# A change to a kernel

A Trainium2 kernel in raw Bass for eight cores. Each change is traced through the code before it is run; then its result is given, and at the end why.

## The inputs

From the reference program:

~~~python
D_MODEL = 2048
BATCH = 2
SEQ = 4096
DEPTH = 1
MIX_WIDTH = D_MODEL
A_WIDTH = MIX_WIDTH // 2
B_WIDTH = MIX_WIDTH - A_WIDTH
CHUNK = 128
A_HEAD_DIM = 128
A_HEADS = A_WIDTH // A_HEAD_DIM
POOL_WINDOWS = (2, 4, 8, 16)
B_GROUPS = len(POOL_WINDOWS)
B_GROUP_DIM = B_WIDTH // B_GROUPS
IN_WIDTH = 2 * A_WIDTH + B_WIDTH
D_FF = 4 * D_MODEL
EPS = 1e-6
kernel_name = "hybrid_sgu_pool_block"
def setup_inputs(seed: int = 0) -> dict:
    key = jax.random.key(seed)
    ks = jax.random.split(key, 16)
    f32 = jnp.float32
    x = jax.random.normal(ks[0], (BATCH, SEQ, D_MODEL), f32)
    g_mix = 1.0 + 0.05 * jax.random.normal(ks[1], (DEPTH, D_MODEL), f32)
    w_in = jax.random.normal(ks[2], (DEPTH, D_MODEL, IN_WIDTH), f32) * D_MODEL ** -0.5
    g_v = 1.0 + 0.05 * jax.random.normal(ks[3], (DEPTH, A_WIDTH), f32)
    w_s = jax.random.normal(ks[4], (DEPTH, A_HEADS, CHUNK, CHUNK), f32) * (0.5 * CHUNK ** -0.5)
    b_s = 1.0 + 0.1 * jax.random.normal(ks[5], (DEPTH, A_HEADS, CHUNK), f32)
    w_pool = jax.random.normal(ks[6], (DEPTH, B_GROUPS, B_GROUP_DIM, B_GROUP_DIM), f32) * B_GROUP_DIM ** -0.5
    pool_scale = 0.5 + 0.1 * jax.random.normal(ks[7], (DEPTH, B_WIDTH), f32)
    w_out = jax.random.normal(ks[8], (DEPTH, MIX_WIDTH, D_MODEL), f32) * MIX_WIDTH ** -0.5
    g_ffn = 1.0 + 0.05 * jax.random.normal(ks[9], (DEPTH, D_MODEL), f32)
    w_up = jax.random.normal(ks[10], (DEPTH, D_MODEL, D_FF), f32) * D_MODEL ** -0.5
    w_down = jax.random.normal(ks[11], (DEPTH, D_FF, D_MODEL), f32) * D_FF ** -0.5
    g_final = 1.0 + 0.05 * jax.random.normal(ks[12], (D_MODEL,), f32)
    return {"x": x, "g_mix": g_mix, "w_in": w_in, "g_v": g_v, "w_s": w_s,
            "b_s": b_s, "w_pool": w_pool, "pool_scale": pool_scale,
            "w_out": w_out, "g_ffn": g_ffn, "w_up": w_up, "w_down": w_down,
            "g_final": g_final}
~~~

## The kernel

This version passes the check below. Parts that the changes do not touch are left out, as marked.

~~~python
from contextlib import ExitStack
import numpy as np
import concourse.bass as bass
import concourse.mybir as mybir
from concourse.bass_utils import run_bass_kernel_spmd
F32 = mybir.dt.float32
BF16 = mybir.dt.bfloat16
AF = mybir.ActivationFunctionType
ALU = mybir.AluOpType
AX = mybir.AxisListType
NCORES = 8
D = 2048
TOK = 1024
SEQ = 4096
KC = 16
HALO = 16
ZL = TOK + HALO
DFF = 8192
EPS = 1e-6
# ... lines 20 to 26 stand in the diff
TL = 896
NRES = 6
SQ_DIRECT = KC - 2
X1_DIRECT = KC - 4
NOUT = 6
FIRST_KS = 10
NPLAIN = 3
STAT_K = 6
HALVES = ((0, 512), (512, 1024))
class Event:
    def __init__(self, sem, step, table, counting):
        self.sem, self.step, self.table, self.counting, self.now = sem, step, table, counting, 0
    def inc(self, *key):
        assert not self.counting or key not in self.table, key
        self.now += self.step
        self.table[key] = self.now
        return self.step
    def at(self, *key):
        return 1 if self.counting else self.table[key]
# ... lines 46 to 49 left out
def build_once(tables, counting):
    nc = bass.Bass("TRN2", target_bir_lowering=False, dynamic_dma_scratch_size=4096)
    stack = ExitStack()
    def event(name, step=1):
        return Event(stack.enter_context(nc.semaphore("s_" + name)), step, tables.setdefault(name, {}), counting)
    def landing(name):
        return event("dma_" + name, 16)
    def dram_in(name, shape):
        return nc.dram_tensor(name, list(shape), F32, kind="ExternalInput").ap()
    xT_d = dram_in("xT", [128 * KC * TOK])
    xh_d = dram_in("xh", [128, KC, HALO])
    def weight_in(name, ntiles):
        return dram_in(name, [ntiles, 128, KC * 128]).rearrange("n p (k c) -> p n k c", c=128)
    w_zc_d = dram_in("w_zc", [128 * KC * ZA * 128])
    w_zb_d = dram_in("w_zb", [ZA, 128, KS * 128])
    w_zd_d = dram_in("w_zd", [ZA, 128, (KC - KS) * 128])
    w_in_d = weight_in("w_in", 18)
    w_out_d = weight_in("w_out", 4)
    w_op_d = dram_in("w_op", [NOUT, 128, 2 * KC * 128])
    w_up_d = dram_in("w_up", [DFF // 256, 128, 2 * KC * 128])
    w_down_d = dram_in("w_down", [NFB * 8, 128, 2 * KC * 128])
    wsT_d = dram_in("wsT", [128, 8, 128])
    mask_d = dram_in("mask", [128, 8, 128])
    wpool_d = dram_in("wpool", [128, 4, 2, 256])
# ... lines 74 to 80 stand in the diff
        k1 = PIECES[PIECES.index(k0) + 1]
        return src[128 * width * k0:128 * width * k1].rearrange("(p k c) -> p k c", p=128, k=k1 - k0)
    def piece_of(k):
        return max(p for p in PIECES if p <= k)
    def whole(src):
        return src.rearrange("p (n k c) -> p n k c", n=2, c=128)
    def quarters(src):
        return src.rearrange("p (u k c) -> p u k c", u=4, c=128)
    def KD(k):
        return (k % 2) * 8 + k // 2
    def out_block(i, k0, nk):
        t0, t1 = PASSES[i]
        return out_d[:, KC * t0 + k0 * (t1 - t0):KC * t0 + (k0 + nk) * (t1 - t0)]
    B0 = 4224
    X0 = B0
    H0 = X0 + 66048
    S0 = H0 + 32768
    R0 = S0 + 32768
    A0 = R0 + 2 * 14336
    C0 = A0 + 24576
    cur = [C0]
    def sb(name, shape, dt, off):
        return nc.alloc_sbuf_tensor_at(name, list(shape), dt, offset=off)
    def calloc(name, shape, dt, nbytes):
        off = cur[0]
# ... lines 106 to 112 stand in the diff
    xr_mid = sb("xr_mid", [128, 8, TOK], F32, X0 + 16384)
    wx = sb("wx", [128, 2, KC, 128], BF16, X0 + 16384 + 6 * 4096)
    xr_h = sb("xr_h", [128, 8, TOK], F32, H0)
    hT = sb("hT", [128, KC, TOK], BF16, H0)
    vh = sb("vh", [128, 8, TOK], BF16, S0)
    vf = sb("vf", [128, 2, TOK], F32, S0 + 16384)
    sqv = sb("sqv", [128, 1024], F32, S0 + 24576)
    mtmp = sb("mtmp", [128, 2, 512], F32, S0 + 28672)
    h2T = sb("h2T", [128, KC, TOK], BF16, S0)
    hu_a = sb("hu_a", [128, 12, TOK], BF16, A0)
    hu_b = sb("hu_b", [128, 2, TOK], BF16, C0 + 4096)
    ringP = sb("ringP", [128, 4, KC, 128], BF16, X0 + 49664)
    ftmp0 = sb("ftmp0", [128, 3, 512], F32, X0 + 49664 + 8192)
# ... lines 126 to 128 left out
    rsr = sb("rsr", [1, TOK], F32, S0 + 16384)
    rs_hi = sb("rs_hi", [1, TOK], BF16, S0 + 20480)
    rs_lo = sb("rs_lo", [1, TOK], BF16, S0 + 22528)
    rs_lo2 = sb("rs_lo2", [1, TOK], BF16, S0 + 24576)
# ... lines 133 to 135 left out
    wstb = sb("wstb", [128, ZA, KS * 128], F32, R0 + 3 * 8192)
    wstd = sb("wstd", [128, ZA, (KC - KS) * 128], F32, S0)
    ringall = sb("ringall", [128, 2 * NSLOT, KC, 128], BF16, R0)
# ... lines 139 to 147 left out
    zpart = [sb("zpart%d" % i, [128, TOK], F32, C0 + 4096 * i) for i in range(2)]
    sqf = sb("sqf", [128, TOK], F32, C0)
    bs_t = calloc("bs_t", [128, 1024], F32, 4096)
    rstd_bc = calloc("rstd_bc", [128, TOK], F32, 4096)
    hx = sb("hx", [128, 3, 8, 512], BF16, cur[0])
    hx_end = cur[0] + 24704
    sqacc = sb("sqacc", [128, TOK], F32, cur[0])
    wpool = calloc("wpool", [128, 4, 2, 256], BF16, 4096)
    sq_end = [sb("sq_end%d" % i, [128, TOK], BF16, cur[0] + 2048 * i) for i in range(2)]
    wsT = calloc("wsT", [128, 8, 128], BF16, 2048)
    maskt = calloc("maskt", [128, 8, 128], BF16, 2048)
    sqr = calloc("sqr", [128, 2, TOK], BF16, 4096)
    xst_off = cur[0]
    xstage = [calloc("xstage%d" % i, [128, TOK], F32, 4160) for i in range(2)]
    tmpA = sb("tmpA", [128, ZL], F32, xst_off)
    xL = sb("xL", [128, D], F32, xst_off)
    zpart.append(sb("zpart2", [128, TOK], F32, xst_off))
    tmpB = sb("tmpB", [128, ZL], F32, xst_off + 4160)
    sqp = [sb("sqp%d" % i, [128, TOK], F32, xst_off + 4160 * i) for i in range(2)]
    sq_mid = [sb("sq_mid%d" % i, [128, TOK], BF16, xst_off + 4160 * i) for i in range(2)]
# ... lines 168 to 170 left out
    vecs = calloc("vecs", [128, 56], F32, 224)
    invc = calloc("invc", [128, 4, 16], F32, 256)
    xh = calloc("xh", [128, KC, HALO], F32, 1024)
# ... lines 174 to 186 left out
    GA, GB = (0, 1, 2), (3, 4, 5)
    def gain(g, k):
        return vecs[:, g + k:g + k + 1]
# ... lines 190 to 201 left out
    def slab2(n):
        return ringall[:, 2 * home(n):2 * home(n) + 2, :, :]
# ... lines 204 to 207 left out
    def job_banks(j):
        return 2 * (j % 3), 2 * (j % 3) + 1
    J_U, J_V, J_POOL, J_OUT, J_UP = 4, (12, 13, 14, 15, 18, 21, 24, 27), (16, 19, 22, 25), 28, 44
# ... lines 211 to 251 left out
        return dst[:, c, KD(k), :]
    def sq_slot(n, T):
        return sqr[:, n // 2, (n % 2) * 512:(n % 2) * 512 + T]
    BLOCKS = ((0, 4), (4, 2), (6, 4), (10, 4), (14, 2))
    OUTS = ((), (4, 8), (12,), (), ())
    LASTP = len(PASSES) - 1
    def w_cols(m0, n, k):
        dst, c = last_place(m0)
        return dst[:, c:c + n, KD(k), :]
    def xl_cols(m0, n):
        return xL[:, 128 * m0:128 * (m0 + n)]
    XL_TURNS = [(ga, gb, m0, n) for ga in range(4) for gb in range(4) for m0, n in ((0, 4), (4, 8), (12, 4))]
# ... lines 264 to 270 stand in the diff
    xr_in = [landing("xr%d" % i) for i in range(NOUT)]
    xs_in = [landing("xs%d" % i) for i in range(2)]
    outer_in = [landing("outer%d" % i) for i in range(2)]
# ... lines 274 to 283 stand in the diff
    halo_mm, halo_out, rs_split, col_mm, col_out = event("halo_mm"), event("halo_out"), event("rs_split"), event("col_mm"), event("col_out")
    pool_out = event("pool_out")
    u_mm, u_mul, u_gelu = event("u_mm"), event("u_mul"), event("u_gelu")
    ws_masked = event("ws_masked")
    v_mm, v_gelu, v_sq, v_mean, v_rs, v_norm = event("v_mm"), event("v_gelu"), event("v_sq"), event("v_mean"), event("v_rs"), event("v_norm")
    pm_mm, pm_s, pm_v = event("pm_mm"), event("pm_s"), event("pm_v")
    mix_mm, mix_add, mix_mul = event("mix_mm"), event("mix_add"), event("mix_mul")
    wo_mm, x1_out, h2_out, x1_sq, x1_acc, x1_hilo, x1_stat = (event("wo_mm"), event("x1_out"), event("h2_out"), event("x1_sq"), event("x1_acc"),
                                                             event("x1_hilo"), event("x1_stat"))
    up_mm, up_mul, up_sq, r2_ln, r2 = event("up_mm"), event("up_mul"), event("up_sq"), event("r2_ln"), event("r2")
    table_in, h_norm, h_sum, mx_sum = event("table_in"), event("h_norm"), event("h_sum"), event("mx_sum")
    w_sum, prod, copied, copy_sum, relu_s, act_s, comb, act_v, act_sum = (event("w_sum"), event("prod"), event("copied"), event("copy_sum"),
                                                                         event("relu_s"), event("act_s"), event("comb"), event("act_v"), event("act_sum"))
    t_mm, t_add, t_sq, t_acc, t_hilo, t_stat, t_ln, t_rstd, t_gain, t_out = (event("t_mm"), event("t_add"), event("t_sq"), event("t_acc"), event("t_hilo"),
                                                                            event("t_stat"), event("t_ln"), event("t_rstd"), event("t_gain"), event("t_out"))
    xl_turn, xl_mm, xl_add, xl_sq, xl_gain, xl_part, xl_ln, xl_rstd, xl_v, xl_s = (
        event("xl_turn"), event("xl_mm"), event("xl_add"), event("xl_sq"), event("xl_gain"), event("xl_part"), event("xl_ln"), event("xl_rstd"),
        event("xl_v"), event("xl_s"))
    def tensor_program(pe):
        def stat_x(k):
            if k % 2 == 0:
                pe.wait_ge(sq_v.sem, sq_v.at(k))
            else:
                pe.wait_ge(sq_s.sem, sq_s.at(k))
            pe.matmul(ps[:, 6, :], ones[:, :], sqr[:, k % 2, 0:512], start=(k == 0), stop=(k == KC - 1))
            pe.matmul(ps[:, 7, :], ones[:, :], sqr[:, k % 2, 512:1024], start=(k == 0), stop=(k == KC - 1)).then_inc(stat.sem, stat.inc(k))
        def wait_chunk(k):
            pe.wait_ge(w_cast.sem, w_cast.at(piece_of(k)))
            if k % 2 == 0:
# ... lines 313 to 319 stand in the diff
        for k in range(KS):
# ... lines 321 to 341 stand in the diff
                pe.wait_ge(ln_done.sem, ln_done.at(1))
# ... lines 343 to 350 stand in the diff
                pe.matmul(ps[:, b0, :], w(k), rhs(k)[:, 0:512], start=(k == 0), stop=(k == KC - 1))
                ins = pe.matmul(ps[:, b1, :], w(k), rhs(k)[:, 512:1024], start=(k == 0), stop=(k == KC - 1))
                if k == KC - 1:
                    last = ins
                if between is not None:
                    between(k)
            return last
        def halo_share(m0, m1, k):
            per = m1 - m0
            for i in range(per * k, per * k + per):
                m, c = m0 + i // KC, i % KC
                ins = pe.matmul(ps[:, 7, m * HALO:(m + 1) * HALO], ringall[:, m, c, :], hh[:, c, :], start=(c == 0), stop=(c == KC - 1))
            if k == KC - 1:
                ins.then_inc(halo_mm.sem, halo_mm.inc(m1 - 1))
        pe.wait_ge(z6_in.sem, z6_in.at())
        pe.wait_ge(z_out.sem, z_out.at(5, 1))
        pe.wait_ge(halo_sq.sem, halo_sq.at())
        pe.wait_ge(halo_h.sem, halo_h.at())
        pe.wait_ge(z_out.sem, z_out.at("sum", 0, 1))
        def beside_z6(k):
            ins = pe.matmul(ps[:, 6, 0:HALO], ones[:, :], sqh[:, k, :], start=(k == 0), stop=(k == KC - 1))
# ... lines 372 to 378 stand in the diff
                pe.wait_ge(halo_ln.sem, halo_ln.at())
            if k >= 8:
                i = k - 8
                for t in (rs_hi, rs_lo, rs_lo2):
                    ins = pe.matmul(ps[:, 6, i:i + 1], t[0:1, i * 128:(i + 1) * 128], ones[0:1, 0:1], start=(i == 0 and t is rs_hi), stop=(i == 7 and t is rs_lo2))
            if k == KC - 1:
# ... lines 385 to 391 stand in the diff
            if m % 2 == 0:
                pe.wait_ge(slot_in[home(n)].sem, slot_in[home(n)].at(n))
            if m == 0:
                pe.wait_ge(z_out.sem, z_out.at("sum", 2, 1))
            elif m < 3:
                pe.wait_ge(z_out.sem, z_out.at(5 + m, 1))
            else:
                pe.wait_ge(u_mul.sem, u_mul.at(m - 3, 1))
            proj(J_U + m, lambda k: slab(n, m % 2, k), lambda k: hT[:, k, :],
                 (lambda k: halo_share(6, 8, k)) if m == 0 else None).then_inc(u_mm.sem, u_mm.inc(m))
        def mixing(i):
            pe.wait_ge(v_norm.sem, v_norm.at(i))
# ... lines 404 to 415 left out
        for i in range(8):
# ... lines 417 to 420 left out
            b0, b1 = job_banks(J_V[i])
            for k in range(KC):
                lhsT = hT[:, k, i * 128:(i + 1) * 128]
                pe.matmul(ps[:, b0, :], lhsT, ringall[:, 6:10, k, :], start=(k == 0), stop=(k == KC - 1))
                ins = pe.matmul(ps[:, b1, :], lhsT, ringall[:, 0:4, k, :], start=(k == 0), stop=(k == KC - 1))
            ins.then_inc(v_mm.sem, v_mm.inc(i))
            if 3 <= i <= 6:
                g = i - 3
                if g == 0:
                    pe.wait_ge(cstp_in.sem, cstp_in.at("wpool"))
                pe.wait_ge(pool_out.sem, pool_out.at(2 * g + 1))
                for mmi in range(2):
# ... lines 433 to 437 left out
                    b0, b1 = job_banks(J_POOL[g] + mmi)
                    for kc in range(2):
                        lhsT = wpool[:, g, kc, mmi * 128:(mmi + 1) * 128]
# ... lines 441 to 447 left out
        def out_mm(m, ks, halves):
            banks = job_banks(J_OUT + m)
            for k in ks:
                for half in halves:
                    c0, c1 = HALVES[half]
                    ins = pe.matmul(ps[:, banks[half], :], wo_w(m, k), MIX(k)[:, c0:c1], start=(k == 8), stop=(k == 7))
# ... lines 454 to 474 left out
        def product(q, unit, bank, rhs, first, ks=range(8)):
            for p in ks:
                ins = pe.matmul(ps[:, bank, :], wslot[q % 2][:, unit, p, :], rhs(p), start=(first and p == 0), stop=(p == 7), skip_group_check=not first)
# ... lines 478 to 489 left out
        def fresh_pair(q, R):
            x, y, z, v = pair_banks(q)
            fb = PAIRS[q][1]
            first = ((3, 0, z, "z"), (4, 3, y, "y"), (1, 4, x, "x"), (6, 5, v, "v"))
            for n, unit, bank, name in first:
                wait_bank(q, name, bank)
            pe.wait_ge(w_sum.sem, w_sum.at(q, "all"))
            for ps_ in ([[p] for p in range(8)] if q == NOUT else [range(7), [7]]):
# ... lines 498 to 501 left out
                for n, unit, bank, name in first:
# ... lines 503 to 541 left out
        for f in range(2 * NPLAIN):
# ... lines 543 to 551 left out
            b0, b1 = job_banks(J_UP + f)
# ... lines 553 to 583 left out
        for i, (t0, t1) in enumerate(PASSES):
            for m in range(KC):
# ... lines 586 to 596 left out
                for k in range(FB):
# ... lines 598 to 603 left out
                    ins = pe.matmul(ps[:, t % 6, 0:t1 - t0], down_w(m, k), MIX(k)[:, t0:t1], start=(k == 0), stop=(k == FB - 1))
# ... lines 605 to 608 left out
            elif i == 1:
                pe.wait_ge(comb.sem, comb.at(NPAIR - 1, "z"))
            else:
                pe.wait_ge(t_ln.sem, t_ln.at(i - 2))
            tail_sum(i, [0, 1], True, False).then_inc(t_stat.sem, t_stat.inc(i, "acc"))
            pe.wait_ge(t_sq.sem, t_sq.at(i, KC - 2))
            tail_sum(i, [2], False, False).then_inc(t_stat.sem, t_stat.inc(i, "direct"))
        for j, (m0, n) in enumerate(BLOCKS):
            t = len(PASSES) * KC + j
            pe.wait_ge(t_add.sem, t_add.at(t - 6))
            for k in range(FB):
                if j == 0 and k == FIRST_KS:
                    end_sum(LASTP)
# ... lines 622 to 631 stand in the diff
                act.activation(out=hT[:, k, :], in_=xf[:, k, :], func=AF.Copy, scale=gain(G_MIX, k)).then_inc(h_s.sem, h_s.inc(k))
            else:
                if k >= 2:
                    act.wait_ge(stat.sem, stat.at(k - 2))
                act.activation(out=sqr[:, 1, :], in_=xf[:, k, :], func=AF.Square).then_inc(sq_s.sem, sq_s.inc(k))
# ... lines 637 to 643 stand in the diff
        act.wait_ge(const_set.sem, const_set.at("eps"))
        act.wait_ge(stat.sem, stat.at(KC - 1))
        for half, (c0, c1) in enumerate(HALVES):
            act.activation(out=rstd_bc[:, c0:c1], in_=ps[:, 6 + half, :], func=AF.Ln, bias=EPSB, scale=1.0 / D).then_inc(ln_done.sem, ln_done.inc(half))
        for half, (c0, c1) in enumerate(HALVES):
            act.wait_ge(ln_done.sem, ln_done.at(half))
            act.activation(out=rstd_bc[:, c0:c1], in_=rstd_bc[:, c0:c1], func=AF.Exp, scale=-0.5).then_inc(rstd.sem, rstd.inc(half))
        act.wait_ge(halo_stat.sem, halo_stat.at())
        act.activation(out=rstd_h[:, :], in_=ps[:, 6, 0:HALO], func=AF.Ln, bias=EPSB, scale=1.0 / D).then_inc(halo_ln.sem, halo_ln.inc())
        act.wait_ge(halo_ln.sem, halo_ln.at())
        act.activation(out=rstd_h[:, :], in_=rstd_h[:, :], func=AF.Exp, scale=-0.5).then_inc(halo_rstd.sem, halo_rstd.inc())
        act.wait_ge(col_mm.sem, col_mm.at())
        act.activation(out=rstd_col[:, :], in_=ps[:, 6, 0:8], func=AF.Copy).then_inc(col_out.sem, col_out.inc())
# ... lines 657 to 661 left out
        for i in range(8):
# ... lines 663 to 666 left out
            for hb in range(2):
                act.activation(out=vf[:, s, 512 * hb:512 * hb + 512], in_=ps[:, job_banks(J_V[i])[hb], :], func=AF.Gelu_apprx_tanh,
                               scale=rstd_col[:, i:i + 1]).then_inc(v_gelu.sem, v_gelu.inc(i, hb))
            if 3 <= i <= 6:
                g = i - 3
                act.wait_ge(pm_mm.sem, pm_mm.at(g))
                for mmi in range(2):
                    c = 2 * g + mmi
                    act.activation(out=pooled[:, c, 0:512], in_=ps[:, job_banks(J_POOL[g] + mmi)[0], :], func=AF.Copy,
# ... lines 676 to 680 left out
        def square_x1(m, c0=0, c1=TOK):
# ... lines 682 to 684 left out
        def halve_h(m, c0=0, c1=TOK):
# ... lines 686 to 774 left out
        def end_root(i):
            t0, t1 = PASSES[i]
            act.wait_ge(t_stat.sem, t_stat.at(i, "all"))
            act.activation(out=rstd_bc[:, t0:t1], in_=ps[:, 6 + i % 2, 0:t1 - t0], func=AF.Ln, bias=EPSB, scale=1.0 / D).then_inc(t_ln.sem, t_ln.inc(i))
            act.wait_ge(t_ln.sem, t_ln.at(i))
            act.activation(out=rstd_bc[:, t0:t1], in_=rstd_bc[:, t0:t1], func=AF.Exp, scale=-0.5).then_inc(t_rstd.sem, t_rstd.inc(i))
        for i, (t0, t1) in enumerate(PASSES):
            T = t1 - t0
            for m in range(KC):
# ... lines 784 to 786 left out
                if m == 0:
                    dst = sqacc[:, t0:t1]
# ... lines 789 to 798 left out
                act.activation(out=dst, in_=XR(m)[:, t0:t1], func=AF.Square).then_inc(t_sq.sem, t_sq.inc(i, m))
                if i == LASTP:
                    act.activation(out=XR(m)[:, t0:t1], in_=XR(m)[:, t0:t1], func=AF.Copy, scale=gain(G_FIN, m)).then_inc(t_gain.sem, t_gain.inc(m))
# ... lines 802 to 818 left out
    def vector_program(dve):
        dve.memset(ones[:, :], 1.0).then_inc(const_set.sem, const_set.inc("ones"))
        dve.memset(epst[:, :], EPS).then_inc(const_set.sem, const_set.inc("eps"))
        dve.memset(mhalf[:, :], -0.5).then_inc(const_set.sem, const_set.inc("mhalf"))
        def cast_chunk(k):
            k1 = PIECES[PIECES.index(k) + 1]
            m0 = 0 if k < KS else ZA
            dve.wait_ge(wc_in[k].sem, wc_in[k].at())
            dve.tensor_copy(out=ringall[:, m0:m0 + ZA, k:k1, :].rearrange("p n k c -> p k n c"),
                            in_=wstc[:, k:k1, :].rearrange("p k (n c) -> p k n c", n=ZA)).then_inc(w_cast.sem, w_cast.inc(k))
        def chunk(k):
            if k in wc_in:
                cast_chunk(k)
                dve.wait_ge(x_in[k].sem, x_in[k].at())
            if k % 2 == 0:
                if k >= 2:
                    dve.wait_ge(stat.sem, stat.at(k - 2))
# ... lines 836 to 853 stand in the diff
        for j in range(ZA):
# ... lines 855 to 861 stand in the diff
        dve.tensor_tensor(out=sqh[:, :, :], in0=xh[:, :, :], in1=xh[:, :, :], op=ALU.mult).then_inc(halo_sq.sem, halo_sq.inc())
# ... lines 863 to 869 stand in the diff
                    dve.wait_ge(za_s.sem, za_s.at(m))
                dve.tensor_tensor(out=dst, in0=ps[:, banks[half], :], in1=zpart[m][:, c0:c1], op=ALU.add).then_inc(z_out.sem, z_out.inc("sum", m, half))
                dve.wait_ge(z_out.sem, z_out.at("sum", m, half))
                dve.tensor_tensor(out=dst, in0=dst, in1=rstd_bc[:, c0:c1], op=ALU.mult).then_inc(z_out.sem, z_out.inc(m, half))
        def pooling(c):
            g = c // 2
            win = 2 << g
            E = zE[:, c, :]
            dve.wait_ge(halo_out.sem, halo_out.at(5 if c < 6 else 7))
            dve.tensor_tensor(out=tmpA[:, 1:ZL], in0=E[:, 1:ZL], in1=E[:, 0:ZL - 1], op=ALU.add).then_inc(pool_out.sem, pool_out.inc("add", c, 2))
            dve.wait_ge(pool_out.sem, pool_out.at("add", c, 2))
            src, dst = tmpA, tmpB
# ... lines 882 to 886 left out
                src, dst = dst, src
                sh *= 2
            dve.scalar_tensor_tensor(out=pooled[:, c, :], in0=src[:, HALO:ZL], scalar=1.0 / win, in1=E[:, HALO:ZL], op0=ALU.mult, op1=ALU.subtract)
            if c == 0:
                dve.wait_ge(halo_in.sem, halo_in.at("invc"))
            dve.tensor_tensor(out=ptmp[:, :], in0=src[:, HALO:2 * HALO], in1=invc[:, g, :], op=ALU.mult).then_inc(pool_out.sem, pool_out.inc("edge", c))
            dve.wait_ge(pool_out.sem, pool_out.at("edge", c))
            dve.tensor_tensor(out=pooled[:, c, 0:HALO], in0=ptmp[:, :], in1=E[:, HALO:2 * HALO], op=ALU.subtract).then_inc(pool_out.sem, pool_out.inc(c))
        def halo_evac(lo, hi):
            n = hi - lo
            dve.wait_ge(halo_mm.sem, halo_mm.at(hi - 1))
            dve.wait_ge(halo_rstd.sem, halo_rstd.at())
# ... lines 899 to 905 stand in the diff
            pooling(m - 6)
        for m in range(8):
            dve.wait_ge(u_mm.sem, u_mm.at(m))
            for half, (c0, c1) in enumerate(HALVES):
                if m > 0:
                    dve.wait_ge(u_gelu.sem, u_gelu.at(m - 1, half))
                dve.tensor_tensor(out=mtmp[:, half, :], in0=ps[:, job_banks(J_U + m)[half], :], in1=rstd_bc[:, c0:c1],
                                  op=ALU.mult).then_inc(u_mul.sem, u_mul.inc(m, half))
            if m < 6:
                pooling(2 + m)
        dve.wait_ge(cstp_in.sem, cstp_in.at("wpool"))
        dve.tensor_tensor(out=wsT[:, :, :], in0=wsT[:, :, :], in1=maskt[:, :, :], op=ALU.mult).then_inc(ws_masked.sem, ws_masked.inc())
        dve.wait_ge(cst_in.sem, cst_in.at("bs"))
# ... lines 919 to 926 left out
        for i in range(8):
            s = i % 2
            if 3 <= i <= 6:
                g = i - 3
                dve.wait_ge(pm_mm.sem, pm_mm.at(g))
                for mmi in range(2):
                    c = 2 * g + mmi
                    dve.tensor_scalar(out=pooled[:, c, 512:1024], in0=ps[:, job_banks(J_POOL[g] + mmi)[1], :], scalar1=gain(PSC, c), scalar2=None,
# ... lines 935 to 942 left out
        def x1_half(m, half):
# ... lines 944 to 947 left out
            dve.tensor_tensor(out=XR(m)[:, c0:c1], in0=ps[:, job_banks(J_OUT + m)[half], :], in1=(xstage[m] if m < 2 else XR(m))[:, c0:c1], op=ALU.add).then_inc(x1_out.sem, x1_out.inc(m, half))
# ... lines 949 to 1060 left out
        def plain_out(f):
            dve.wait_ge(up_mm.sem, up_mm.at(f))
            for half, (c0, c1) in enumerate(HALVES):
                if f > 0:
                    dve.wait_ge(up_sq.sem, up_sq.at(f - 1, half))
                dve.scalar_tensor_tensor(out=rtmp[:, half, :], in0=ps[:, job_banks(J_UP + f)[half], :], scalar=0.0, in1=rstd_bc[:, c0:c1],
# ... lines 1067 to 1133 left out
        def final_group(k0):
            t0, t1 = PASSES[LASTP]
            T = t1 - t0
            tiles = xr_mid[:, k0 - 4:k0, t0:t1] if 4 <= k0 < 12 else xr_h[:, k0 if k0 < 4 else k0 - 8:k0 + 4 if k0 < 4 else k0 - 4, t0:t1]
            dve.wait_ge(t_gain.sem, t_gain.at(k0 + 3))
            dve.tensor_tensor(out=tiles, in0=tiles, in1=rstd_bc[:, t0:t1].unsqueeze(1).broadcast_to([128, 4, T]), op=ALU.mult).then_inc(t_out.sem, t_out.inc(LASTP, k0))
        for i, (t0, t1) in enumerate(PASSES):
            T = t1 - t0
            for m in range(KC):
                t = i * KC + m
                dve.wait_ge(t_mm.sem, t_mm.at(t))
                dve.tensor_tensor(out=XR(m)[:, t0:t1], in0=XR(m)[:, t0:t1], in1=ps[:, t % 6, 0:T], op=ALU.add).then_inc(t_add.sem, t_add.inc(t))
                if 1 < m <= SQ_DIRECT:
                    dve.wait_ge(t_sq.sem, t_sq.at(i, m - 1))
                    dve.tensor_tensor(out=sqacc[:, t0:t1], in0=sqacc[:, t0:t1], in1=rtmp[:, (m - 1) % 2, 0:T], op=ALU.add).then_inc(t_acc.sem, t_acc.inc(i, m - 1))
                    dve.wait_ge(t_acc.sem, t_acc.at(i, m - 1))
                if m == SQ_DIRECT:
                    if i > 0:
                        dve.wait_ge(t_stat.sem, t_stat.at(i - 1, "acc"))
                    dve.tensor_copy(out=sq_slot(0, T), in_=sqacc[:, t0:t1]).then_inc(t_hilo.sem, t_hilo.inc(i, "hi"))
                    dve.wait_ge(t_hilo.sem, t_hilo.at(i, "hi"))
                    dve.tensor_tensor(out=sq_slot(1, T), in0=sqacc[:, t0:t1], in1=sq_slot(0, T), op=ALU.subtract).then_inc(t_hilo.sem, t_hilo.inc(i, "lo"))
# ... lines 1156 to 1164 left out
        for j, (m0, n) in enumerate(BLOCKS):
# ... lines 1166 to 1172 left out
            for k0 in OUTS[j]:
                final_group(k0)
        dve.wait_ge(xl_sq.sem, xl_sq.at(3))
        dve.tensor_reduce(out=ssL[:, 5:6], in_=ssL[:, 0:4], axis=AX.X, op=ALU.add).then_inc(xl_part.sem, xl_part.inc(0))
# ... lines 1177 to 1183 left out
    def gpsimd_program(pool):
        pool.wait_ge(b_cast.sem, b_cast.at(2))
        pool.wait_ge(wz_in[0].sem, wz_in[0].at("d"))
        pool.dma_start(out=ringall[:, 6, :, :], in_=w_in_d[:, 16, :, :]).then_inc(z6_in.sem, z6_in.inc())
        pool.wait_ge(wz_in[1].sem, wz_in[1].at("d"))
        pool.dma_start(out=ringall[:, 7, :, :], in_=w_in_d[:, 17, :, :]).then_inc(slot_in[3].sem, slot_in[3].inc(3))
# ... lines 1190 to 1197 left out
        pool.tensor_tensor(out=rsr[:, :], in0=rstd_bc[0:1, :], in1=rs_hi[:, :], op=ALU.subtract).then_inc(rs_split.sem, rs_split.inc("rest"))
        pool.wait_ge(rs_split.sem, rs_split.at("rest"))
# ... lines 1200 to 1204 left out
        pool.dma_start(out=wsT[:, :, :], in_=wsT_d[:, :, :]).then_inc(cstp_in.sem, cstp_in.inc("ws"))
        pool.dma_start(out=maskt[:, :, :], in_=mask_d[:, :, :]).then_inc(cstp_in.sem, cstp_in.inc("mask"))
        pool.dma_start(out=wpool[:, :, :, :], in_=wpool_d[:, :, :, :]).then_inc(cstp_in.sem, cstp_in.inc("wpool"))
# ... lines 1208 to 1219 left out
        pool.wait_ge(const_set.sem, const_set.at("mhalf"))
# ... lines 1221 to 1259 left out
        pool.wait_ge(prod.sem, prod.at(NPAIR - 2, 6))
        load_last(4)
        pool.wait_ge(prod.sem, prod.at(NPAIR - 1, 6))
        for j in (3, 5, 6, 7):
            load_last(j)
        pool.wait_ge(gf_in.sem, gf_in.at())
        for j, g0 in ((0, 0), (2, 4)):
            pool.wait_ge(xl_sq.sem, xl_sq.at(j))
            pool.tensor_tensor(out=xl_cols(g0, 4), in0=xl_cols(g0, 4), in1=gf_t[:, 128 * g0:128 * g0 + 512], op=ALU.mult).then_inc(xl_gain.sem, xl_gain.inc(g0))
    def sync_program(sp):
        for k0, k1 in zip(PIECES, PIECES[1:]):
            if k0 == KS:
# ... lines 1272 to 1283 stand in the diff
        sp.dma_start(out=bs_t[:, :], in_=bs_d[:, :]).then_inc(cst_in.sem, cst_in.inc("bs"))
        sp.wait_ge(pool_out.sem, pool_out.at(7))
        def load_x(dst, m, done, key):
            k0 = piece_of(m)
            sp.dma_start(out=dst, in_=piece(xT_d, TOK, k0)[:, m - k0, :]).then_inc(done.sem, done.inc(key))
        for m in range(2):
            load_x(xstage[m][:, :], m, xs_in[m], m)
        for m in range(4, 10):
            load_x(XR(m), m, xr_in[m // 2 - 2], m % 2)
        sp.wait_ge(v_mm.sem, v_mm.at(7))
        for m in range(2, 4):
            sp.wait_ge(xs_in[m % 2].sem, xs_in[m % 2].at(m % 2))
# ... lines 1296 to 1298 left out
        sp.wait_ge(wo_mm.sem, wo_mm.at(3, 1))
        for m in range(10, 12):
            load_x(XR(m), m, xr_in[m // 2 - 2], m % 2)
        sp.wait_ge(prod.sem, prod.at(NPAIR - 1, 6))
        sp.dma_start(out=gf_t[:, :], in_=gf_d[:, :]).then_inc(gf_in.sem, gf_in.inc())
        for i in range(LASTP):
            t0, t1 = PASSES[i]
            for m in range(KC):
                sp.wait_ge(t_out.sem, t_out.at(i, m))
                sp.dma_start(out=out_block(i, m, 1), in_=XR(m)[:, t0:t1]).then_inc(st_out.sem, st_out.inc(i, m))
        t0, t1 = PASSES[LASTP]
        for k0 in range(0, KC, 4):
            tiles = xr_mid[:, k0 - 4:k0, t0:t1] if 4 <= k0 < 12 else xr_h[:, k0 if k0 < 4 else k0 - 8:k0 + 4 if k0 < 4 else k0 - 4, t0:t1]
            sp.wait_ge(t_out.sem, t_out.at(LASTP, k0))
            sp.dma_start(out=out_block(LASTP, k0, 4).rearrange("p (m t) -> p m t", t=t1 - t0), in_=tiles).then_inc(st_out.sem, st_out.inc(LASTP, k0))
        for m0, n, done in ((14, 2, xl_v), (0, 4, xl_s), (8, 2, xl_v), (10, 4, xl_v)):
            sp.wait_ge(done.sem, done.at(m0))
            sp.dma_start(out=out_d[:, KC * TL + 128 * m0:KC * TL + 128 * (m0 + n)], in_=xl_cols(m0, n)).then_inc(st_out.sem, st_out.inc("rows", m0))
        sp.wait_ge(st_out.sem, st_out.at("rows", 10))
        sp.wait_ge(sta_out.sem, sta_out.at())
# ... lines 1319 to 1336 left out
def _host_inputs(x, g_mix, w_in, g_v, w_s, b_s, w_pool, pool_scale, w_out, g_ffn, w_up, w_down, g_final):
    f32 = np.float32
    x = np.asarray(x, f32)
    def tiles(w):
        w = np.asarray(w, f32)[0]
        kb, nt = w.shape[0] // D, w.shape[1] // 128
        w = w.reshape(kb, KC, 128, nt, 128).transpose(0, 3, 2, 1, 4)
        return np.ascontiguousarray(w.reshape(kb * nt, 128, KC * 128))
    w_in2, w_out2, w_up2, w_down2 = tiles(w_in), tiles(w_out), tiles(w_up), tiles(w_down)
    def in_pairs(w, order):
        n = w.shape[0] // 2
        w = w.reshape(n, 2, 128, KC, 128)[:, :, :, order, :]
        return np.ascontiguousarray(w.transpose(0, 2, 1, 3, 4).reshape(n, 128, 2 * KC * 128))
# ... lines 1350 to 1353 left out
    def pieces(a):
        return np.concatenate([np.ascontiguousarray(a[:, k0:k1]).ravel() for k0, k1 in zip(PIECES, PIECES[1:])])
    def by_chunk(w):
        n = w.shape[0]
        return np.ascontiguousarray(w.reshape(n, 128, KC, 128).transpose(1, 2, 0, 3).reshape(128, KC, n * 128))
    w_zc = pieces(np.concatenate([by_chunk(w_in2[16:16 + ZA])[:, :KS], by_chunk(w_in2[16 + ZA:22])[:, KS:]], axis=1))
    w_zb = np.ascontiguousarray(w_in2[16 + ZA:22][:, :, :KS * 128])
    w_zd = np.ascontiguousarray(w_in2[16:16 + ZA][:, :, KS * 128:])
    w_in2 = np.ascontiguousarray(np.concatenate([w_in2[:16], w_in2[22:]]))
    def chunked(a):
        return np.ascontiguousarray(a.T.reshape(KC, 128, a.shape[0]).transpose(1, 0, 2))
    wsT = np.ascontiguousarray(np.asarray(w_s, f32)[0].transpose(2, 0, 1))
    s_idx = np.arange(128)[:, None, None]
    t_idx = np.arange(128)[None, None, :]
    mask = np.ascontiguousarray(np.broadcast_to((s_idx <= t_idx), (128, 8, 128)).astype(f32))
    wpool = np.ascontiguousarray(np.asarray(w_pool, f32)[0].reshape(4, 2, 128, 256).transpose(2, 0, 1, 3))
    gvt = np.ascontiguousarray(np.broadcast_to(np.asarray(g_v, f32)[0][None, :], (128, 1024)))
    bst = np.ascontiguousarray(np.broadcast_to(np.asarray(b_s, f32)[0].reshape(1, 1024), (128, 1024)))
    gft = np.ascontiguousarray(np.broadcast_to(np.asarray(g_final, f32)[None, :], (128, D)))
    vecs = np.zeros((128, 56), f32)
    vecs[:, 0:16] = np.asarray(g_mix, f32)[0].reshape(16, 128).T
    vecs[:, 16:32] = np.asarray(g_ffn, f32)[0].reshape(16, 128).T
# ... lines 1376 to 1388 stand in the diff
        else:
            xh = chunked(x[b, t0 - HALO:t0, :])
            cnt = np.broadcast_to(wins[:, None], (4, HALO))
# ... lines 1392 to 1397 stand in the diff
    return in_maps
def kernel(x, g_mix, w_in, g_v, w_s, b_s, w_pool, pool_scale, w_out, g_ffn, w_up, w_down, g_final):
    in_maps = _host_inputs(x, g_mix, w_in, g_v, w_s, b_s, w_pool, pool_scale, w_out, g_ffn, w_up, w_down, g_final)
    nc = build_program()
    res = run_bass_kernel_spmd(nc, in_maps, core_ids=list(range(NCORES)))
    out = np.empty((2, SEQ, D), np.float32)
    for c in range(NCORES):
        b, q = divmod(c, 4)
        o = np.asarray(res.results[c]["outT"], np.float32)
        for t0, t1 in PASSES:
            blk = o[:, KC * t0:KC * t1].reshape(128, KC, t1 - t0)
            out[b, q * TOK + t0:q * TOK + t1, :] = blk.transpose(2, 1, 0).reshape(t1 - t0, D)
        out[b, q * TOK + TL:(q + 1) * TOK, :] = o[:, KC * TL:]
    return out
~~~

## The check

Each version is built for the chip and then run in the instruction-level simulator with its race detector on. The run must end, and the outputs must be finite and agree with the reference within bounds. A version can fail by a data race, a semaphore race, a deadlock, NaN or inf, wrong values, a read of memory that it has not written, or a refusal by the build. The simulator fills memory that was never written with NaN and refuses most reads of bytes that still belong to an earlier tile.

## Change 1, to the kernel above

~~~diff
--- before.py
+++ after.py
@@ -20,7 +20,7 @@
 NSLOT = 5
 ZA = 3
 KS = 7
-PIECES = [0, 1, 2, 3, 4, 5, 6, KS, 9, 11, 13, 15, 16]
+PIECES = [0, 1, 2, 3, 4, 5, 6, KS, 9, 11, 13, 14, 15, 16]
 FB = 16
 NFB = DFF // (FB * 128)
 PASSES = ((0, 448), (448, 704), (704, 896))
@@ -74,7 +74,7 @@
     gv_d = dram_in("gvt", [128, 1024])
     bs_d = dram_in("bst", [128, 1024])
     gf_d = dram_in("gft", [128, D])
-    vecs_d = dram_in("vecs", [128, 56])
+    x0v_d = dram_in("x0v", [128, 56 + TOK])
     invc_d = dram_in("invc", [128, 4, 16])
     out_d = nc.dram_tensor("outT", [128, KC * TOK], F32, kind="ExternalOutput").ap()
     def piece(src, width, k0):
@@ -106,7 +106,8 @@
         cur[0] += (nbytes + 31) // 32 * 32
         assert cur[0] <= 229344, cur[0]
         return sb(name, shape, dt, off)
-    xf = sb("xf", [128, KC, TOK], F32, X0)
+    xv = sb("xv", [128, 56 + TOK], F32, X0)
+    xf = sb("xf", [128, KC, TOK], F32, X0 + 224)
     uT = sb("uT", [128, 8, TOK], BF16, X0)
     zE = sb("zE", [128, 8, ZL], F32, X0 + 16384)
     pooled = sb("pooled", [128, 8, TOK], BF16, X0 + 49664)
@@ -264,7 +265,7 @@
     x_in = {k: landing("x%d" % k) for k in PIECES[:-1]}
     wc_in = {k: landing("wc%d" % k) for k in PIECES[:-1]}
     wz_in = [landing("wz%d" % j) for j in range(ZA)]
-    vecs_in, halo_in, cst_in, cstp_in = landing("vecs"), landing("halo"), landing("cst"), landing("cstp")
+    halo_in, cst_in, cstp_in = landing("halo"), landing("cst"), landing("cstp")
     z6_in, wo01_in, wx_in, gf_in = landing("z6"), landing("wo01"), landing("wx"), landing("gf")
     slot_in = [landing("slot%d" % i) for i in range(NSLOT)]
     wf_in, ringP_in = [landing("wf%d" % i) for i in range(2)], [landing("ringP%d" % i) for i in range(2)]
@@ -274,10 +275,10 @@
     inner_in = [landing("inner%d" % i) for i in range(2)]
     wlast_in = [landing("last%d" % j) for j in range(8)]
     st_out, sta_out = landing("st"), landing("sta")
-    const_set = event("const_set")
+    const_set, vecs_set = event("const_set"), event("vecs_set")
     w_cast, b_cast, d_cast = event("w_cast"), event("b_cast"), event("d_cast")
     h_s, h_v, sq_s, sq_v, stat = event("h_s"), event("h_v"), event("sq_s"), event("sq_v"), event("stat")
-    za, za_s, za_v, zb, zc, z_late = event("za"), event("za_s"), event("za_v"), event("zb"), event("zc"), event("z_late")
+    z_mm, za_s, za_v = event("z_mm"), event("za_s"), event("za_v")
     ln_done, rstd = event("ln_done"), event("rstd")
     z_out, halo_h, halo_sq, halo_stat, halo_ln, halo_rstd = (event("z_out"), event("halo_h"), event("halo_sq"), event("halo_stat"),
                                                              event("halo_ln"), event("halo_rstd"))
@@ -313,7 +314,7 @@
                 pe.wait_ge(h_s.sem, h_s.at(k))
             else:
                 pe.wait_ge(h_v.sem, h_v.at(k))
-        def z_mm(m, banks, k, first, end):
+        def z_products(m, banks, k, first, end):
             pe.matmul(ps[:, banks[0], :], ringall[:, m, k, :], hT[:, k, 0:512], start=(k == first), stop=(k == end))
             return pe.matmul(ps[:, banks[1], :], ringall[:, m, k, :], hT[:, k, 512:1024], start=(k == first), stop=(k == end))
         pe.wait_ge(const_set.sem, const_set.at("ones"))
@@ -321,21 +322,21 @@
             stat_x(k)
             wait_chunk(k)
             for m in GA:
-                ins = z_mm(m, job_banks(m), k, 0, KS - 1)
+                ins = z_products(m, job_banks(m), k, 0, KS - 1)
                 if k == KS - 1:
-                    ins.then_inc(za.sem, za.inc(m))
+                    ins.then_inc(z_mm.sem, z_mm.inc("first", m))
         for j in range(ZA):
             pe.wait_ge(b_cast.sem, b_cast.at(j))
             pe.wait_ge(za_s.sem, za_s.at(j))
             pe.wait_ge(za_v.sem, za_v.at(j))
             for k in range(KS):
-                z_mm(GB[j], job_banks(j), k, 0, KC - 1)
+                z_products(GB[j], job_banks(j), k, 0, KC - 1)
         for k in range(KS, KC):
             stat_x(k)
             wait_chunk(k)
             for j in range(ZA):
-                ins = z_mm(GB[j], job_banks(j), k, 0, KC - 1)
-        ins.then_inc(zb.sem, zb.inc())
+                ins = z_products(GB[j], job_banks(j), k, 0, KC - 1)
+        ins.then_inc(z_mm.sem, z_mm.inc("middle"))
         for j, banks in enumerate(((6, 7), job_banks(0), job_banks(1))):
             pe.wait_ge(d_cast.sem, d_cast.at(j))
             if j == 0:
@@ -343,8 +344,8 @@
             else:
                 pe.wait_ge(z_out.sem, z_out.at(GB[j - 1], 1))
             for k in range(KS, KC):
-                ins = z_mm(j, banks, k, KS, KC - 1)
-            ins.then_inc(zc.sem, zc.inc(j))
+                ins = z_products(j, banks, k, KS, KC - 1)
+            ins.then_inc(z_mm.sem, z_mm.inc("rest", j))
         def proj(j, w, rhs, between=None):
             b0, b1 = job_banks(j)
             for k in range(KC):
@@ -372,7 +373,7 @@
             if k == KC - 1:
                 ins.then_inc(halo_stat.sem, halo_stat.inc())
             halo_share(0, 6, k)
-        proj(2, lambda k: ringall[:, 6, k, :], lambda k: hT[:, k, :], beside_z6).then_inc(z_late.sem, z_late.inc(6))
+        proj(2, lambda k: ringall[:, 6, k, :], lambda k: hT[:, k, :], beside_z6).then_inc(z_mm.sem, z_mm.inc("late", 6))
         def beside_z7(k):
             if k == 8:
                 pe.wait_ge(rs_split.sem, rs_split.at("lo2"))
@@ -385,7 +386,7 @@
                 ins.then_inc(col_mm.sem, col_mm.inc())
         pe.wait_ge(slot_in[3].sem, slot_in[3].at(3))
         pe.wait_ge(z_out.sem, z_out.at("sum", 1, 1))
-        proj(3, lambda k: ringall[:, 7, k, :], lambda k: hT[:, k, :], beside_z7).then_inc(z_late.sem, z_late.inc(7))
+        proj(3, lambda k: ringall[:, 7, k, :], lambda k: hT[:, k, :], beside_z7).then_inc(z_mm.sem, z_mm.inc("late", 7))
         pe.wait_ge(halo_out.sem, halo_out.at(5))
         for m in range(8):
             n = 4 + m // 2
@@ -622,10 +623,9 @@
                 ins = pe.matmul(ps[:, t % 6, 0:128 * n], MIX(k)[:, TL:TOK], w_cols(m0, n, k), start=(k == 0), stop=(k == FB - 1))
             ins.then_inc(xl_mm.sem, xl_mm.inc(j))
     def scalar_program(act):
-        act.dma_start(out=vecs[:, :], in_=vecs_d[:, :]).then_inc(vecs_in.sem, vecs_in.inc())
         act.wait_ge(const_set.sem, const_set.at("eps"))
         act.activation(out=rstd_h[:, 0:1], in_=epst[:, :], func=AF.Square).then_inc(table_in.sem, table_in.inc("first"))
-        act.wait_ge(vecs_in.sem, vecs_in.at())
+        act.wait_ge(vecs_set.sem, vecs_set.at())
         def chunk(k):
             act.wait_ge(x_in[piece_of(k)].sem, x_in[piece_of(k)].at())
             if k % 2 == 0:
@@ -637,7 +637,7 @@
         for k in range(KS):
             chunk(k)
         for m in GA:
-            act.wait_ge(za.sem, za.at(m))
+            act.wait_ge(z_mm.sem, z_mm.at("first", m))
             act.activation(out=zpart[m][:, 0:512], in_=ps[:, job_banks(m)[0], :], func=AF.Copy).then_inc(za_s.sem, za_s.inc(m))
         for k in range(KS, KC):
             chunk(k)
@@ -836,18 +836,20 @@
                 dve.tensor_tensor(out=sqr[:, 0, :], in0=xf[:, k, :], in1=xf[:, k, :], op=ALU.mult).then_inc(sq_v.sem, sq_v.inc(k))
             else:
                 if k == 1:
-                    dve.wait_ge(vecs_in.sem, vecs_in.at())
+                    dve.wait_ge(vecs_set.sem, vecs_set.at())
                 dve.tensor_scalar(out=hT[:, k, :], in0=xf[:, k, :], scalar1=gain(G_MIX, k), scalar2=None, op0=ALU.mult).then_inc(h_v.sem, h_v.inc(k))
         def z_half(m, half, bank):
             c0, c1 = HALVES[half]
             dve.wait_ge(rstd.sem, rstd.at(half))
             dve.tensor_tensor(out=zE[:, m, HALO + c0:HALO + c1], in0=ps[:, bank, :], in1=rstd_bc[:, c0:c1], op=ALU.mult).then_inc(z_out.sem, z_out.inc(m, half))
+        dve.wait_ge(x_in[0].sem, x_in[0].at())
+        dve.tensor_copy(out=vecs[:, :], in_=xv[:, 0:56]).then_inc(vecs_set.sem, vecs_set.inc())
         for k in range(KS):
             chunk(k)
         for j in range(ZA):
             dve.wait_ge(wz_in[j].sem, wz_in[j].at("b"))
             dve.tensor_copy(out=ringall[:, ZA + j, 0:KS, :], in_=wstb[:, j, :].rearrange("p (k c) -> p k c", c=128)).then_inc(b_cast.sem, b_cast.inc(j))
-            dve.wait_ge(za.sem, za.at(j))
+            dve.wait_ge(z_mm.sem, z_mm.at("first", j))
             dve.tensor_copy(out=zpart[j][:, 512:1024], in_=ps[:, job_banks(j)[1], :]).then_inc(za_v.sem, za_v.inc(j))
         for k in range(KS, KC):
             chunk(k)
@@ -855,7 +857,7 @@
             dve.wait_ge(wz_in[j].sem, wz_in[j].at("d"))
             dve.tensor_copy(out=ringall[:, j, KS:KC, :], in_=wstd[:, j, :].rearrange("p (k c) -> p k c", c=128)).then_inc(d_cast.sem, d_cast.inc(j))
             if j == 0:
-                dve.wait_ge(zb.sem, zb.at())
+                dve.wait_ge(z_mm.sem, z_mm.at("middle"))
             z_half(GB[j], 0, job_banks(j)[0])
             z_half(GB[j], 1, job_banks(j)[1])
         dve.wait_ge(halo_in.sem, halo_in.at("invc"))
@@ -863,7 +865,7 @@
         dve.tensor_tensor(out=hh[:, :, :], in0=xh[:, :, :], in1=vecs[:, G_MIX:G_MIX + KC].unsqueeze(2).broadcast_to([128, KC, HALO]),
                           op=ALU.mult).then_inc(halo_h.sem, halo_h.inc())
         for m, banks in enumerate(((6, 7), job_banks(0), job_banks(1))):
-            dve.wait_ge(zc.sem, zc.at(m))
+            dve.wait_ge(z_mm.sem, z_mm.at("rest", m))
             for half, (c0, c1) in enumerate(HALVES):
                 dst = zE[:, m, HALO + c0:HALO + c1]
                 if half == 0:
@@ -899,7 +901,7 @@
             dve.tensor_tensor(out=zE[:, lo:hi, 0:HALO], in0=ps[:, 7, lo * HALO:hi * HALO].rearrange("p (m t) -> p m t", m=n),
                               in1=rstd_h[:, :].unsqueeze(1).broadcast_to([128, n, HALO]), op=ALU.mult).then_inc(halo_out.sem, halo_out.inc(hi - 1))
         for m in (6, 7):
-            dve.wait_ge(z_late.sem, z_late.at(m))
+            dve.wait_ge(z_mm.sem, z_mm.at("late", m))
             z_half(m, 0, job_banks(m - 4)[0])
             z_half(m, 1, job_banks(m - 4)[1])
             halo_evac(*((0, 6) if m == 6 else (6, 8)))
@@ -1272,12 +1274,15 @@
                 for j in range(ZA):
                     sp.dma_start(out=wstb[:, j, :], in_=w_zb_d[j]).then_inc(wz_in[j].sem, wz_in[j].inc("b"))
             sp.dma_start(out=wstc[:, k0:k1, :], in_=piece(w_zc_d, ZA * 128, k0)).then_inc(wc_in[k0].sem, wc_in[k0].inc())
-            sp.dma_start(out=xf[:, k0:k1, :], in_=piece(xT_d, TOK, k0)).then_inc(x_in[k0].sem, x_in[k0].inc())
-        sp.dma_start(out=xh[:, :, :], in_=xh_d[:, :, :]).then_inc(halo_in.sem, halo_in.inc("xh"))
-        sp.dma_start(out=invc[:, :, :], in_=invc_d[:, :, :]).then_inc(halo_in.sem, halo_in.inc("invc"))
+            if k0 == 0:
+                sp.dma_start(out=xv[:, :], in_=x0v_d[:, :]).then_inc(x_in[k0].sem, x_in[k0].inc())
+            else:
+                sp.dma_start(out=xf[:, k0:k1, :], in_=piece(xT_d, TOK, k0)).then_inc(x_in[k0].sem, x_in[k0].inc())
         sp.wait_ge(w_cast.sem, w_cast.at(piece_of(KC - KS - 1)))
         for j in range(ZA):
             sp.dma_start(out=wstd[:, j, :], in_=w_zd_d[j]).then_inc(wz_in[j].sem, wz_in[j].inc("d"))
+        sp.dma_start(out=xh[:, :, :], in_=xh_d[:, :, :]).then_inc(halo_in.sem, halo_in.inc("xh"))
+        sp.dma_start(out=invc[:, :, :], in_=invc_d[:, :, :]).then_inc(halo_in.sem, halo_in.inc("invc"))
         sp.wait_ge(z_out.sem, z_out.at(1, 1))
         sp.wait_ge(slot_in[4].sem, slot_in[4].at(4))
         sp.dma_start(out=gv_t[:, :], in_=gv_d[:, :]).then_inc(cst_in.sem, cst_in.inc("gv"))
@@ -1376,13 +1381,14 @@
     vecs[:, 32:48] = np.asarray(g_final, f32).reshape(16, 128).T
     vecs[:, 48:56] = np.asarray(pool_scale, f32)[0].reshape(8, 128).T
     common = {"w_in": w_in2, "w_zc": w_zc, "w_zb": w_zb, "w_zd": w_zd, "w_out": np.ascontiguousarray(w_out2[:4]), "w_op": w_op, "w_up": w_up2, "w_down": w_down2, "wsT": wsT, "mask": mask,
-              "wpool": wpool, "gvt": gvt, "bst": bst, "gft": gft, "vecs": vecs}
+              "wpool": wpool, "gvt": gvt, "bst": bst, "gft": gft}
     in_maps = []
     wins = np.array([2, 4, 8, 16], f32)
     for c in range(NCORES):
         b, q = divmod(c, 4)
         t0 = q * TOK
-        xT = pieces(chunked(x[b, t0:t0 + TOK, :]))
+        xc = chunked(x[b, t0:t0 + TOK, :])
+        xT = pieces(xc)
         if q == 0:
             xh = np.zeros((128, KC, HALO), f32)
             cnt = np.minimum(np.arange(HALO, dtype=f32)[None, :] + 1.0, wins[:, None])
@@ -1392,6 +1398,7 @@
         invc = np.ascontiguousarray(np.broadcast_to((1.0 / cnt).astype(f32)[None], (128, 4, HALO)))
         m = dict(common)
         m["xT"] = xT
+        m["x0v"] = np.concatenate([vecs, xc[:, 0, :]], axis=1)
         m["xh"] = xh
         m["invc"] = invc
         in_maps.append(m)
~~~

### Trace

1. The diff in order.
 - `PIECES` splits 13..15 into 13 and 14.
 - DRAM input `vecs` becomes `x0v` [128, 56+TOK].
 - New tensor `xv` at X0; `xf` moves to X0 + 224.
 - Landing `vecs` goes; event `vecs_set` arrives; `za, zb, zc, z_late` merge into `z_mm`.
 - The PE helper `z_mm` is renamed `z_products`; its increments go to the event `z_mm`.
 - ACT loses its `vecs` DMA, waits on `vecs_set`, and takes `z_mm` "first".
 - DVE copies `xv[:, 0:56]` into `vecs`; its waits are renamed.
 - SP loads piece 0 through `xv`; the `xh` and `invc` DMAs move after the `wstd` loads.
 - The host builds `x0v` and drops `vecs`.

2. Pieces. The list is 0..6, 7, 9, 11, 13, 14, 15, 16. `piece(src, width, 13)` gives k1 = 14, elements 128·w·13 to 128·w·14; key 14 gives 14 to 15; key 15 gives 15 to 16. The host's `pieces` concatenates over the same list, so device and host offsets agree. In `chunk`, `if k in wc_in` now fires at 14: DVE casts `ringall[:, 3:6, 14:15, :]`, increments `w_cast` with key 14, and waits `x_in[14]`. PE's `wait_chunk(14)` uses `piece_of(14)` = 14, and ACT's `x_in[piece_of(k)]` gives 14. Every waited key has an increment.

3. Does the extra cast make a cycle? At k = 14 DVE casts, then waits `stat.at(12)`. PE's `stat_x(12)` needs `sq_v(12)`, done at DVE's chunk 12. PE at 13 needs `w_cast.at(13)`, `sq_s(13)` and `h_v(13)`, all produced before chunk 14 is reached. No cycle. SP's `w_cast.at(piece_of(KC - KS - 1))` is `piece_of(8)` = 7, unchanged, and that cast covers chunks 7 and 8.

4. The moved buffer. `xv` holds 1080·4 = 4320 bytes, X0 to X0 + 4320. `xf` is 65536 bytes, X0 + 224 to X0 + 65760. H0 is X0 + 66048, so `hT` is clear by 288 bytes. `xf[:, 0, :]` spans X0 + 224 to X0 + 4320, exactly `xv[:, 56:1080]`. Chunk 1 begins at X0 + 4320, so the piece 1 DMA does not touch `xv`. All offsets are multiples of 32 (B0 = 4224, 224 = 7·32), which meets the element alignment in the Trainium skill's SBUF page.

5. Does a later tenant of the region meet an `xf` reader not yet finished? The first printed tenant is `zE`, written by `z_half(3, ...)` after `z_mm.at("middle")`. The matmul carrying that increment follows `stat_x(15)` and `wait_chunk(15)`, so PE had passed `sq_s(15)`, `sq_v(14)`, `h_v(15)`, `h_s(14)` and all earlier ones. Those are every read of `xf` on ACT and DVE. The shift changes which chunk a `zE` row overlaps, but all chunks are covered. `uT` at X0 covers the old `vecs` bytes: it is written for the u jobs, long after ACT passed `vecs_set`, which the copying instruction raises on completion. `pooled`, up to X0 + 66048, is also first written after "middle". Closed by the "middle" chain.

6. `vecs` readiness. The writer is `dve.tensor_copy(out=vecs[:, :], in_=xv[:, 0:56])`, after `x_in[0].at()` = 16, the whole DMA. The Trainium skill's DMA page says the full 16 means all data has landed. ACT waits `vecs_set` before any `gain(G_MIX, k)`. DVE's first gain use is at k = 1, guarded by `dve.wait_ge(vecs_set.sem, vecs_set.at())`, so the same-engine read after write has its semaphore. `halo_h` reads `vecs` later on DVE. Both operands are fp32 SBUF [128, 56]; the shapes match.

7. Could DVE's early wait on `x_in[0]` block? SP issues `wstc` piece 0, then `xv`, with no wait before them in the printed lines. DVE has already raised `const_set`. ACT's table activation needs only `eps`. Nothing circles.

8. Merged semaphore. PE increments in program order: first 0, 1, 2 → 1, 2, 3; middle → 4; rest 0, 1, 2 → 5, 6, 7; late 6 → 8, late 7 → 9. Could a later increment satisfy an earlier wait early? All nine are on PE matmuls, and the Trainium skill's TensorE page states that MATMULs start and complete in program order, so value v means the v-th has finished. ACT waits 1..3. DVE waits 1..3, 4, 5..7, 8, 9, each naming the same instruction as before. Keys are tuples such as ("first", 0), all distinct, so the assertion in `inc` holds.

9. Name collision: inside `tensor_program` the local function `z_mm` would have hidden the event. It is now `z_products`, with all four printed call sites renamed, so `z_mm.sem` resolves to the event. Leftover uses of `za`, `zb`, `zc`, `z_late` or `vecs_in` on unprinted lines cannot be checked; every printed use is renamed.

10. Semaphore count: `x14`, `wc14`, `vecs_set` and `z_mm` add four; `vecs`, `za`, `zb`, `zc` and `z_late` remove five. Net minus one, so the pool is not stretched by this change.

11. Moved halo DMAs. They sit behind SP's wait on `w_cast.at(7)`, raised in DVE's chunk 7, which needs no halo data. The next SP wait, `z_out.at(1, 1)`, does depend on DVE passing `halo_in.at("invc")`, but both DMAs are issued before it. `halo_in` counts xh = 16, invc = 32. Does the shared semaphore let a partial count pass? The printed readers wait only for 32, the full total of both, so no mixed completion can satisfy it.

12. Host and residual reloads. `xc` is [128, 16, 1024]; `np.concatenate([vecs, xc[:, 0, :]], axis=1)` is [128, 1080] float32, equal to `x0v_d`. `xT` still contains piece 0, so `load_x` for m = 0 reads valid DRAM. For m = 9, `piece_of` = 9, index 0; for m = 10, index 1; both unchanged. The device drops input `vecs` and `common` drops it too.

13. Weighing. No fault has appeared. The riskiest new access is the read of `vecs` by ACT and DVE after the DVE copy out of `xv`, closed by `vecs_set` on both engines; next is the 224-byte shift of `xf` under `zE`, closed by "middle" (value 4). The remaining doubt is the unprinted lines. The forecast is that the version passes.

Verdict before the run: it passes the check (chance of passing: 92 in 100).

### Result

The version read memory that it had not written, or went out of bounds.

~~~text
RuntimeError: Attempt to read data for sbuf tensor xf_44 (id: 7) accessed memory that's potentially conflicting with
  - xv_43 (line 103, 
~~~

## Trying a fix

The message, cut after `xv_43 (line 103, `, refuses a read through `xf_44` of bytes that belong to `xv_43`. Change 1 loads piece 0 with a DMA to `xv[:, :]`, 1080 fp32 per partition, X0 to X0 + 4320. `xf[:, 0, :]` starts at X0 + 224 and spans exactly 4096 of those bytes, but `chunk(0)` reads it as `xf` in the ACT copy and the DVE square. Semaphores order the data; ownership does not pass between two allocations. The repair must give writer and readers one tensor. Making `xv` the whole 56 + KC * TOK columns and `xf` a view of it keeps the combined load and mends both readers at once, without a special case for k = 0. The DMA then needs its destination limited to the first 1080 columns.

~~~diff
--- before.py
+++ after.py
@@ -107,6 +107,6 @@
         assert cur[0] <= 229344, cur[0]
         return sb(name, shape, dt, off)
-    xv = sb("xv", [128, 56 + TOK], F32, X0)
-    xf = sb("xf", [128, KC, TOK], F32, X0 + 224)
+    xv = sb("xv", [128, 56 + KC * TOK], F32, X0)
+    xf = xv[:, 56:56 + KC * TOK].rearrange("p (k t) -> p k t", t=TOK)
     uT = sb("uT", [128, 8, TOK], BF16, X0)
     zE = sb("zE", [128, 8, ZL], F32, X0 + 16384)
@@ -1276,5 +1276,5 @@
             sp.dma_start(out=wstc[:, k0:k1, :], in_=piece(w_zc_d, ZA * 128, k0)).then_inc(wc_in[k0].sem, wc_in[k0].inc())
             if k0 == 0:
-                sp.dma_start(out=xv[:, :], in_=x0v_d[:, :]).then_inc(x_in[k0].sem, x_in[k0].inc())
+                sp.dma_start(out=xv[:, 0:56 + TOK], in_=x0v_d[:, :]).then_inc(x_in[k0].sem, x_in[k0].inc())
             else:
                 sp.dma_start(out=xf[:, k0:k1, :], in_=piece(xT_d, TOK, k0)).then_inc(x_in[k0].sem, x_in[k0].inc())
~~~

Piece 0 is now written and read through one allocation, so no foreign owner remains under `xf[:, 0, :]`. Addresses stay the same: the tensor ends at X0 + 65760, 288 bytes below H0, and no semaphore count moves. The new risks are the view's slicing and a fault that the early stop hid, such as in the moved halo loads or the merged `z_mm` counts. Both look sound in the printed lines, so a pass is likely. Chance of passing: 90 in 100.

The patched version passed the check.

The pass confirms that reads of chunk 0 through a view of `xv` are accepted, and no second fault appeared; it was not run on a chip. The patch only quiets the check: addresses, instructions and waits are those of change 1, with nothing given up. The try's "ownership does not pass between two allocations" is too wide: a write passes it, as when `zE` takes over bytes of `xf`. No other printed place needs the same mend.

## Why change 1 failed

The rule is in the check's own text: the simulator refuses most reads of bytes that still belong to an earlier tile. A write under a tensor's own name gives it the bytes. Before the change, the piece 0 DMA went to `xf[:, k0:k1, :]`, so every chunk was written under the name that its readers used. Which of the chunk 0 reads met the refusal first the printed part does not say.

A chip has no tensor names: the row holds the right x values, and the readers wait for `x_in[0]` at its full 16, which the Trainium skill's DMA page says means all data has landed. By the code only the checker objects; not run on a chip.

The trace in hindsight. Step 4 is where the fault was missed, though its sums are right. It computed that "`xf[:, 0, :]` spans X0 + 224 to X0 + 4320, exactly `xv[:, 56:1080]`" and treated the coincidence of addresses as proof that the read is good. Asking which write under the name `xf` fills chunk 0 would have given the answer: none.

Step 6 followed the copy from `xv` to `vecs`, which is written and read under the proper names, and step 13 called it the riskiest access; the aliased read of chunk 0 was the one to rank first. Step 13's forecast of a pass was false. Step 10's net of minus one is right. Step 4's end of X0 + 65760 and its 288 bytes before H0 hold for the patched version too, whose single tensor ends at the same address.

To carry over. When a change writes bytes through one tensor and reads them through another tensor allocated over them, check for each read that the latest write of those bytes was made under the reader's own allocation (or a view of it); equal addresses do not satisfy this simulator.
